# A change to a kernel

A Trainium2 kernel in Tile. Each change is traced through the code before it is run; then its result is given, and at the end why.

## The inputs

From the reference program:

~~~python
D_MODEL = 1024
BATCH = 1
SEQ = 1024
DEPTH = 1
DEC_BATCH = 8
DEC_SEQ = 1
PAST_LEN = 8192
PAGE_SIZE = 128
GDN_HEADS = 4
GDN_HEAD_DIM = 128
GDN_WIDTH = GDN_HEADS * GDN_HEAD_DIM
CONV_W = 4
GDN_CHUNK = 64
S5_WIDTH = D_MODEL - GDN_WIDTH
S5_GROUP = 16
S5_GROUPS = S5_WIDTH // S5_GROUP
S5_STATE = 64
MIX_WIDTH = GDN_WIDTH + S5_WIDTH
D_FF = 4 * D_MODEL
N_PROJ = 3 * GDN_WIDTH + GDN_WIDTH + 2 * GDN_HEADS + S5_WIDTH
DN_ALPHA = (2.0 * DEPTH) ** 0.25
DN_BETA = (8.0 * DEPTH) ** -0.25
NORM_EPS = 1e-6
kernel_name = "hymba_gdn_s5_deepnorm_step"
_first_inputs = setup_inputs
~~~

The reference program's inputs, by name, type and shape:

~~~text
x_prompt: float32 [1, 1024, 1024]
x_sample: float32 [8, 1, 1024]
state_gdn: float32 [1, 8, 4, 128, 128]
state_conv: float32 [1, 8, 3, 1536]
state_ssm_re: float32 [1, 8, 32, 64]
state_ssm_im: float32 [1, 8, 32, 64]
w_in: float32 [1, 1024, 2568]
w_conv: float32 [1, 4, 1536]
gdn_a_log: float32 [1, 4]
gdn_dt_bias: float32 [1, 4]
gdn_norm_w: float32 [1, 128]
s5_a_re: float32 [1, 32, 64]
s5_a_im: float32 [1, 32, 64]
s5_b_re: float32 [1, 32, 64, 16]
s5_b_im: float32 [1, 32, 64, 16]
s5_c_re: float32 [1, 32, 16, 64]
s5_c_im: float32 [1, 32, 16, 64]
s5_d: float32 [1, 512]
s5_log_dt: float32 [1, 32]
w_glu: float32 [1, 512, 512]
b_glu: float32 [1, 512]
w_out: float32 [1, 1024, 1024]
ln1_g: float32 [1, 1024]
ln1_b: float32 [1, 1024]
w_ff1: float32 [1, 1024, 4096]
w_ff2: float32 [1, 4096, 1024]
ln2_g: float32 [1, 1024]
ln2_b: float32 [1, 1024]
~~~

## The kernel

This version passes the check below. Parts that the changes do not touch are left out, as marked.

~~~python
import numpy as np
from contextlib import ExitStack
import concourse.bass as bass
import concourse.bacc as bacc
import concourse.tile as tile
from concourse import mybir
from concourse.bass_utils import run_bass_kernel_spmd
F32 = mybir.dt.float32
F32R = mybir.dt.float32r
AF = mybir.ActivationFunctionType
OP = mybir.AluOpType
PSUM = bass.MemoryType.PSUM
DRAM = bass.MemoryType.DRAM
NT = 1032
NP = 1024
BLK = [(0, 344), (344, 344), (688, 344)]
PBLK = [(0, 384), (384, 384), (768, 264)]
ALPHA = float(2.0 ** 0.25)
TWO_PI = 2.0 * np.pi
class Kernel:
    def __init__(self, ctx, tc, a):
        self.ctx, self.tc, self.nc, self.a = ctx, tc, tc.nc, a
        pool = lambda name, bufs, **k: ctx.enter_context(tc.tile_pool(name=name, bufs=bufs, **k))
        self.cp = pool("consts", 1)
        self.wp = pool("weights", 3)
        self.bp = pool("big", 16)
        self.dp = pool("scratch", 1, space=DRAM)
    def const(self, name, shape, src=None, dt=F32):
        t = self.cp.tile(shape, dt, name=name, tag=name)
        if src is not None:
            self.nc.sync.dma_start(t, self.a[src])
        return t
    def big(self, name, dt=F32, pool=None):
        return (pool or self.bp).tile([128, NT], dt, name=name, tag="big")
    def role(self, name, tag, bufs, dt=F32):
        return self.pa.tile([128, NT], dt, name=name, tag=tag, bufs=bufs)
    def cv(self, name, dt=F32):
        return self.role(name, "cv", 2, dt)
    def qk(self, name, dt=F32):
        return self.role(name, "qkv", 12, dt)
    def zt(self, name):
        return self.zp.tile([128, 384], F32, name=name, tag="zt")
    def psum(self, mm, sm, ch=0):
        if getattr(self, "ps_ctx", None):
            self.ps_ctx.close()
        self.ps_ctx = ExitStack()
        p = lambda name, n: self.ps_ctx.enter_context(
            self.tc.tile_pool(name=name, bufs=n, space=PSUM, reuse_waits="tile"))
        self.mm, self.sm = p("mm", mm), p("sm", sm)
        self.ch = p("ch", ch) if ch else None
    def psm(self, name="ps"):
        return self.sm.tile([128, 512], F32, name=name, tag="sm")
    def pch(self, name="pc"):
        return self.ch.tile([128, 512], F32, name=name, tag="ch")
    def tmp(self, name, n, dt=F32, bufs=2, p=128):
        return self.tp.tile([p, n], dt, name=name, tag=name, bufs=bufs)
    def split(self, src, hi, lo, scale=None, lo_eng=None):
        nc = self.nc
        if scale is None:
            nc.scalar.activation(hi, src, AF.Copy)
            (lo_eng or nc.vector).tensor_tensor(lo, src, hi.bitcast(F32), op=OP.subtract)
        else:
            nc.scalar.activation(hi, src, AF.Copy, scale=scale)
            nc.vector.scalar_tensor_tensor(lo, src, scale, hi.bitcast(F32), op0=OP.mult, op1=OP.subtract)
    def load_w(self, src, pool=None):
        nc = self.nc
        raw = self.wp.tile([128, 512], F32, name="wraw", tag="wraw", bufs=2)
        nc.sync.dma_start(raw, src)
        if pool is None:
            hi = self.wp.tile([128, 512], F32R, name="whi", tag="whi")
            lo = self.wp.tile([128, 512], F32R, name="wlo", tag="wlo")
        else:
            hi, lo = pool
        self.split(raw, hi, lo, lo_eng=self.wlo)
        r = lambda z: z.rearrange("p (k m) -> p k m", m=128)
        return r(hi), r(lo)
    def load_w8(self, src):
        return [self.load_w(src[:, 0:512]), self.load_w(src[:, 512:1024])]
    def dense(self, w, mov, c0, n, ps):
        self.dense_k([(w, mov, c0, n, ps)])
    def dense_k(self, units):
        nc = self.nc
        last = 4 * len(units[0][0]) - 1
        for k in range(last + 1):
            for w, mov, c0, n, ps in units:
                hi, lo = w[k // 4]
                mh, ml = mov[k]
                mh, ml = mh[:, c0:c0 + n], ml[:, c0:c0 + n]
                nc.tensor.matmul(ps, hi[:, k % 4, :], mh, start=(k == 0), stop=False)
                nc.tensor.matmul(ps, hi[:, k % 4, :], ml, start=False, stop=False)
                nc.tensor.matmul(ps, lo[:, k % 4, :], mh, start=False, stop=(k == last))
    def mmps(self, n):
        return self.mm.tile([128, 512], F32, name="mm", tag="mm")[:, :n]
    def load_x(self, k):
        raw = self.cv("xraw")
        self.nc.sync.dma_start(raw, self.a["xT"][k])
        hi, lo = self.big("xhi", F32R), self.big("xlo", F32R)
        self.split(raw, hi, lo)
        self.xs.append((hi, lo))
    def setup(self):
        nc = self.nc
        c = self.const
        wba = self.sp.tile([128, 64], F32, name="wba", tag="wba")
# ... lines 104 to 117 left out
        self.ones = c("ones", [128, 128])
        nc.vector.memset(self.ones, 1.0)
        self.onesd = c("onesd", [128, 128])
        nc.vector.memset(self.onesd, 1.0 / 1024)
        self.mhalf = c("mhalf", [128, 1])
        nc.vector.memset(self.mhalf, -0.5)
        self.phalf = c("phalf", [128, 8])
        nc.vector.memset(self.phalf, 0.5)
        self.sraw = c("sraw", [128, 12, 8])
        self.ncp = c("ncp", [128, 12, 3])
        self.w16h = c("w16h", [128, 8, 16], dt=F32R)
        w3 = wba.rearrange("p (k m) -> p k m", m=8)
        nc.scalar.activation(self.w16h[:, :, 0:8], w3, AF.Copy)
        nc.vector.tensor_tensor(self.w16h[:, :, 8:16], w3, self.w16h[:, :, 0:8].bitcast(F32), op=OP.subtract)
    def ba(self):
        nc = self.nc
        c = self.const
        ab = self.cv("ab")[:16]
        for c0, n in BLK:
            ps = self.mmps(n)[:16]
# ... lines 138 to 142 left out
        pp = self.psm()
        pt = pp[:, :64].rearrange("p (c v) -> p c v", v=8)
        for i in range(8):
            nc.tensor.matmul(pt[:, i, :], ab[:, 128 * i:128 * i + 128], self.e16, start=True, stop=True)
        nc.tensor.matmul(pp[:8, 64:72], ab[:, 1024:1032], self.e16, start=True, stop=True)
        bl = c("bl", [128, 36])
        al = c("al", [128, 36])
        nc.gpsimd.memset(bl[:, 32:36], 0.0)
        nc.gpsimd.memset(al[:, 32:36], 0.0)
        v = nc.vector
        v.tensor_copy(bl[:, :32].rearrange("p (h c) -> p h c", c=8), pt[:, :, 0:4].rearrange("p c h -> p h c"))
        v.tensor_copy(al[:, :32].rearrange("p (h c) -> p h c", c=8), pt[:, :, 4:8].rearrange("p c h -> p h c"))
        v.tensor_copy(bl[:8, 32:36], pp[:8, 64:68])
        v.tensor_copy(al[:8, 32:36], pp[:8, 68:72])
# ... lines 157 to 178 left out
        ps = self.psm()
# ... lines 180 to 198 left out
    def conv_tile(self, t):
        nc = self.nc
        w = self.load_w8(self.a["win"][t])
        raw = self.cv("craw")
        nc.gpsimd.memset(raw[:, 0:3], 0.0)
        for c0, n in BLK:
            ps = self.mmps(n)
            self.dense(w, self.xs, c0, n, ps)
            m = min(n, NP - c0)
            nc.scalar.activation(raw[:, 3 + c0:3 + c0 + m], ps[:, :m], AF.Copy)
            if m < n:
                nc.scalar.activation(self.sraw[:, t, :], ps[:, m:], AF.Copy)
        nc.gpsimd.tensor_scalar(self.ncp[:, t, :], raw[:, 1024:1027], 1.0, None, op0=OP.mult)
        out = self.qk("cx")[:, :NP]
        cw = self.wconv
        nc.scalar.activation(out, raw[:, 0:NP], AF.Copy, scale=cw[:, t, 0:1])
        for j in (1, 2, 3):
            nc.vector.scalar_tensor_tensor(out, raw[:, j:j + NP], cw[:, t, j:j + 1], out, op0=OP.mult, op1=OP.add)
        th = raw[:, 0:NP]
        nc.scalar.activation(th, out, AF.Tanh, scale=0.5)
        nc.scalar.activation(th, th, AF.Identity, bias=self.ones[:, 0:1])
        nc.gpsimd.tensor_tensor(out, th, out, op=OP.mult)
        return out
    def z_tile(self, h):
        nc = self.nc
        w = self.load_w8(self.a["win"][12 + h])
        z = self.big("mixo", pool=self.zpool)
        for c0, n in BLK:
            ps = self.mmps(n)
            self.dense(w, self.xs, c0, n, ps)
            th = self.zt("zt")[:, :n]
            nc.scalar.activation(th, ps, AF.Tanh, scale=0.5)
            nc.vector.scalar_tensor_tensor(z[:, c0:c0 + n], th, 1.0, ps, op0=OP.add, op1=OP.mult)
        return z
    def gdn_prep(self, h, q, k, v, pool):
        nc = self.nc
        V = nc.vector
        uq = []
        for half in range(2):
            p = self.psm()
            for i in range(4):
                c = 4 * half + i
                nc.tensor.transpose(p[:, 128 * i:128 * i + 128], q[:, 128 * c:128 * c + 128], self.ident)
            for i in range(4):
                hc = 8 * h + 4 * half + i
                nc.scalar.activation(self.tmp("junk", 128, bufs=1), p[:, 128 * i:128 * i + 128], AF.Square,
                                     accum_out=self.ssq[:, hc:hc + 1])
            ps = []
            for j in range(2):
                p = self.psm().rearrange("p (c w i) -> p c w i", w=2, i=128)
                ps.append(p)
                for i in range(2):
                    c = 4 * half + 2 * j + i
                    cs = slice(128 * c, 128 * c + 128)
                    nc.tensor.matmul(p[:, i, 0, :], k[:, cs], k[:, cs], start=True, stop=True)
                    nc.tensor.matmul(p[:, i, 1, :], k[:, cs], q[:, cs], start=True, stop=True)
                for i in range(2):
                    hc = 8 * h + 4 * half + 2 * j + i
                    V.scalar_tensor_tensor(self.tmp("junk", 128, bufs=1), p[:, i, 0, :], 1.0, self.ident,
                                           op0=OP.mult, op1=OP.mult, accum_out=self.ssk[:, hc:hc + 1])
            hs = slice(8 * h + 4 * half, 8 * h + 4 * half + 4)
# ... lines 260 to 270 left out
                hc = 8 * h + 4 * half + i
                nc.tensor.transpose(p[:, 128 * i:128 * i + 128], self.gc[:, hc:hc + 1].to_broadcast([128, 128]),
                                    self.ident)
            for i in range(4):
                hc = 8 * h + 4 * half + i
                V.scalar_tensor_tensor(dt[:, i, :], p[:, 128 * i:128 * i + 128], self.gc[:, hc:hc + 1],
                                       self.maskneg, op0=OP.subtract, op1=OP.min)
            nc.scalar.activation(dt, dt, AF.Exp)
            u = self.big("uq", pool=pool)[:, :NP].rearrange("p (c w i) -> p c w i", w=2, i=128)
            for cc in range(4):
                hc = 8 * h + 4 * half + cc
                V.scalar_tensor_tensor(u[:, cc], ps[cc // 2][:, cc % 2], self.s2[:, hc:hc + 1],
                                       dt[:, cc, None, :].to_broadcast([128, 2, 128]),
                                       op0=OP.mult, op1=OP.mult)
            uq.append(u)
        vn = v.rearrange("p (c d) -> p c d", d=128)
        vps = []
        for half in range(2):
            p = self.psm()
            vps.append(p)
            for i in range(4):
                c = 4 * half + i
                nc.tensor.transpose(p[:, 128 * i:128 * i + 128], v[:, 128 * c:128 * c + 128], self.ident)
        for half in range(2):
            for i in range(4):
                c = 4 * half + i
                nc.scalar.activation(vn[:, c, :], vps[half][:, 128 * i:128 * i + 128], AF.Copy,
                                     scale=self.n4[:, 8 * h + c:8 * h + c + 1])
        return vn, uq
    def gdn_invert(self, uqs):
        nc = self.nc
        V = nc.vector
        du = self.dp.tile([16, 4, 32, 32], F32, name="du", tag="du", bufs=2)
        dy = self.dp.tile([16, 4, 32, 32], F32, name="dy", tag="dy", bufs=2)
        for hi in range(2):
            for half in range(2):
                u = uqs[hi][half]
                r = (2 * hi + half) * 4
                for b in range(4):
                    s = slice(32 * b, 32 * b + 32)
                    nc.sync.dma_start(du[r:r + 4, b].rearrange("c j i -> j c i"), u[s, :, 0, s])
                nc.gpsimd.tensor_tensor(u[:, :, 0, :], u[:, :, 0, :],
                                        self.mask32[:, None, :].to_broadcast([128, 4, 128]), op=OP.mult)
        pu = self.cv("pu")[:64, :1024]
        nc.sync.dma_start(pu, du.rearrange("c b j i -> (c b) (j i)"))
        py = self.cv("py")[:64, :1024]
        nc.sync.dma_start(py, self.a["eye32"])
        u3 = pu.rearrange("p (j i) -> p j i", i=32)
        y3 = py.rearrange("p (j i) -> p j i", i=32)
        pt = self.gp.tile([64, 256], F32, name="pt", tag="pt", bufs=1)
        for i in range(31, 0, -1):
            sh = [64, i, 32 - i]
            t3 = pt[:, :i * (32 - i)].rearrange("p (j i) -> p j i", i=32 - i)
            V.tensor_tensor(t3, u3[:, 0:i, i:i + 1].to_broadcast(sh), y3[:, i:i + 1, i:].to_broadcast(sh),
                            op=OP.mult)
            V.tensor_tensor(y3[:, 0:i, i:], y3[:, 0:i, i:], t3, op=OP.subtract)
        nc.sync.dma_start(dy.rearrange("c b j i -> (c b) (j i)"), py)
        return dy
    def gdn_merge(self, uqs, dy):
        nc = self.nc
        V = nc.vector
        lo, up = slice(0, 64), slice(64, 128)
        R = range(2)
        b4 = lambda z: z.rearrange("p (c i) -> p c i", i=128)
        b64 = lambda z: z[:, :256].rearrange("p (c i) -> p c i", i=64)
        for hi in R:
            us = uqs[hi]
            y0 = self.y0
            x0, tt, x1, t64 = [], [], [], []
            for g in R:
                r = (2 * hi + g) * 4
                for b in range(4):
                    s = slice(32 * b, 32 * b + 32)
                    nc.sync.dma_start(y0[g][s, :, s], dy[r:r + 4, b].rearrange("c j i -> j c i"))
            for g in R:
                x0.append(b4(self.tmp("d2", 512)))
                for i in range(4):
                    V.transpose(x0[g][:, i, :], y0[g][:, i, :])
            ps = [b4(self.psm()) for g in R]
            for g in R:
                for i in range(4):
                    nc.tensor.matmul(ps[g][:, i, :], us[g][:, i, 0, :], x0[g][:, i, :], start=True, stop=True)
            for g in R:
                tt.append(b4(self.tmp("d2", 512)))
                nc.scalar.activation(tt[g], ps[g], AF.Copy)
            ps = [b4(self.psm()) for g in R]
            for g in R:
                for i in range(4):
                    nc.tensor.matmul(ps[g][:, i, :], tt[g][:, i, :], y0[g][:, i, :], start=True, stop=True)
            for g in R:
                for s in (lo, up):
                    V.tensor_tensor(us[g][s, :, 0, s], y0[g][s, :, s], ps[g][s, :, s], op=OP.subtract)
            ps = [b4(self.psm()) for g in R]
            for g in R:
                for i in range(4):
                    nc.tensor.transpose(ps[g][lo, i, lo], us[g][lo, i, 0, lo], self.ident[lo, lo])
            for g in R:
                x1.append(b64(self.tmp("x1", 256, p=64)))
                nc.scalar.activation(x1[g], ps[g][lo, :, lo], AF.Copy)
            ps = [b64(self.psm()) for g in R]
            for g in R:
                for i in range(4):
                    nc.tensor.matmul(ps[g][up, i, :], us[g][lo, i, 0, up], x1[g][:, i, :], start=True, stop=True)
            for g in R:
                t64.append(b64(self.tmp("t64", 256)))
                nc.scalar.activation(t64[g][up], ps[g][up], AF.Copy)
            ps = [b64(self.psm()) for g in R]
            for g in R:
                for i in range(4):
                    nc.tensor.matmul(ps[g][lo, i, :], t64[g][up, i, :], us[g][up, i, 0, up], start=True, stop=True)
            for g in R:
                nc.scalar.activation(us[g][lo, :, 0, up], ps[g][lo], AF.Copy, scale=-1.0)
    def gdn_chain(self, heads, qkv, pre, zs):
        nc = self.nc
        V = nc.vector
        S = {h: None for h in heads}
        late = None
        for c in range(8):
            cs = slice(128 * c, 128 * c + 128)
            col = {h: slice(8 * h + c, 8 * h + c + 1) for h in heads}
            u = {h: pre[h][1][c // 4][:, c % 4] for h in heads}
            kd, r, qs, w, o, ps = {}, {}, {}, {}, {}, {}
            p = self.pch()
            for i, h in enumerate(heads):
                nc.tensor.transpose(p[:, 128 * i:128 * i + 128], qkv[h][1][:, cs], self.ident)
            for i, h in enumerate(heads):
                kd[h] = self.tmp("kd", 128, bufs=3)
                nc.scalar.activation(kd[h], p[:, 128 * i:128 * i + 128], AF.Copy, scale=self.edec[:, col[h]])
            for h in heads:
                vn = pre[h][0][:, c, :]
                if c == 0:
                    r[h] = vn
                    continue
                p = self.pch()
                nc.tensor.matmul(p[:, 0:128], qkv[h][1][:, cs], S[h], start=True, stop=True)
                nc.tensor.matmul(p[:, 128:256], qkv[h][0][:, cs], S[h], start=True, stop=True)
                r[h] = self.tmp("gr", 128)
                V.scalar_tensor_tensor(r[h], p[:, 0:128], self.nege[:, col[h]], vn, op0=OP.mult, op1=OP.add)
                qs[h] = self.tmp("gqs", 128)
                nc.scalar.activation(qs[h], p[:, 128:256], AF.Copy, scale=self.egc[:, col[h]])
            for h in heads:
                p = self.pch()
                nc.tensor.matmul(p[:, 0:128], u[h][:, 0, :], r[h], start=True, stop=True)
                w[h] = self.tmp("gw", 128)
                V.tensor_copy(w[h], p[:, 0:128])
            for h in heads:
                ps[h] = p = self.pch()
                nc.tensor.matmul(p[:, 0:128], kd[h], w[h], start=True, stop=True)
                nc.tensor.matmul(p[:, 128:256], u[h][:, 1, :], w[h], start=True, stop=True)
            for h in heads:
                S2 = self.tmp("gS%d" % (h % 2), 128)
                if c:
                    V.scalar_tensor_tensor(S2, S[h], self.egl[:, col[h]], ps[h][:, 0:128], op0=OP.mult, op1=OP.add)
                else:
                    V.tensor_copy(S2, ps[h][:, 0:128])
                S[h] = S2
            for h in heads:
                o[h] = self.tmp("go", 128, bufs=4)
                if c:
                    V.tensor_tensor(o[h], ps[h][:, 128:256], qs[h], op=OP.add)
                else:
                    V.tensor_copy(o[h], ps[h][:, 128:256])
            if late:
                late()
            def late(c=c, cs=cs, col=col, o=o):
                p = self.pch()
                for i, h in enumerate(heads):
                    nc.tensor.transpose(p[:, 128 * i:128 * i + 128], o[h], self.ident)
                for i, h in enumerate(heads):
                    V.scalar_tensor_tensor(zs[h][:, cs], p[:, 128 * i:128 * i + 128], self.gnw, zs[h][:, cs],
                                           op0=OP.mult, op1=OP.mult)
            for h in heads:
                sso = self.tmp("sso", 1)
                nc.scalar.activation(self.tmp("junk", 128, bufs=1), o[h], AF.Square, accum_out=sso)
                nc.gpsimd.tensor_scalar(sso, sso, 1.0 / 128, self.cq[:, col[h]], op0=OP.mult, op1=OP.add)
                nc.gpsimd.tensor_tensor(sso, sso, self.mhalf[:, 0:1], op=OP.pow)
# ... lines 447 to 452 left out
    def gdn_sample(self, zs):
        nc = self.nc
        V = nc.vector
        arena = self.qk("arena")
        used = [0]
        def c(name, shape):
            n = int(np.prod(shape[1:]))
            z = arena[:shape[0], used[0]:used[0] + n]
            used[0] += n
            assert used[0] <= NT
            if len(shape) == 3:
                z = z.rearrange("p (a b) -> p a b", b=shape[2])
            if len(shape) == 4:
                z = z.rearrange("p (a b c) -> p a b c", b=shape[2], c=shape[3])
            return z
# ... lines 468 to 470 left out
        for j in range(4):
            src = hist[:, :, j, :] if j < 3 else self.sraw
            dst = y if j == 0 else t
            V.tensor_tensor(dst, src, cw[:, :, j:j + 1].to_broadcast([128, 12, 8]), op=OP.mult)
            if j:
# ... lines 476 to 493 left out
        nc.tensor.matmul(rn, self.ones[:64, :], rd, start=True, stop=True)
        qk = c("qk_s", [128, 32, 2])
        V.tensor_tensor(qk[:, :, 0], x2[:, 32:64], rn[:, 32:64], op=OP.mult)
        V.scalar_tensor_tensor(qk[:, :, 1], x2[:, 0:32], float(128 ** -0.5), rn[:, 0:32], op0=OP.mult, op1=OP.mult)
        dg = c("dg_s", [8, 2, 4, 8])
        egs = c("egs", [8, 4])
# ... lines 500 to 508 left out
        t32 = c("t32_s", [128, 32])
        V.tensor_tensor(t32, qk[:, :, 0], qk[:, :, 1], op=OP.mult)
        p2 = self.psm()
        nc.tensor.matmul(p2[:, 0:32], self.ones, t32, start=True, stop=True)
        s0 = []
        prow = self.qk("prow")[:, :NP].rearrange("p (a e) -> p a e", e=128)
        pb = [self.psm().rearrange("p (a e) -> p a e", e=128) for _ in range(2)]
        for p in pb:
            V.memset(p, 0.0)
        for h in range(4):
            s = self.big("s0")[:, :NP].rearrange("p (b e) -> p b e", e=128)
            nc.sync.dma_start(s, self.a["sgdn"][h])
            s0.append(s)
            for b in range(8):
                r = 32 * (b % 4)
                nc.tensor.matmul(pb[h // 2][r:r + 2, 2 * (h % 2) + b // 4, :], qk[:, 8 * h + b, :], s[:, b, :],
                                 start=True, stop=True)
        for i in range(2):
# ... lines 527 to 561 left out
        rows = self.zp.tile([96, 384], F32R, name="rows", tag="zt")[:, :256]
# ... lines 563 to 579 left out
    def s5_params(self):
        nc = self.nc
        V, G = nc.vector, nc.gpsimd
        sp = self.sp
        C = lambda name, shape, src=None: self._s5c(name, shape, src)
        are, aim, ldt = C("are", [128, 32], "are"), C("aim", [128, 32], "aim"), C("ldt", [128, 32], "ldt")
        self.h0 = C("h0", [128, 32, 8], "h0")
# ... lines 587 to 598 left out
        V.tensor_tensor(er, are, dt, op=OP.mult)
# ... lines 600 to 602 left out
        MAGIC = 12582912.0
# ... lines 604 to 617 left out
        def renorm(a, b):
            V.tensor_tensor(t1, a, a, op=OP.mult)
            V.tensor_tensor(t2, b, b, op=OP.mult)
            V.tensor_tensor(t1, t1, t2, op=OP.add)
            V.tensor_scalar(m, t1, -0.5, 1.5, op0=OP.mult, op1=OP.add)
            V.tensor_tensor(a, a, m, op=OP.mult)
            V.tensor_tensor(b, b, m, op=OP.mult)
        def cmul(o, a, b, w1, w2, nb=None):
            (orr, oi), (ar, ai), (br, bi) = o, a, b
            V.tensor_tensor(w1, ar, br, op=OP.mult)
            V.tensor_tensor(w2, ai, bi, op=OP.mult)
            V.tensor_tensor(orr, w1, w2, op=OP.subtract)
            V.tensor_tensor(w1, ar, bi, op=OP.mult)
            V.tensor_tensor(w2, ai, br, op=OP.mult)
            V.tensor_tensor(oi, w1, w2, op=OP.add)
# ... lines 633 to 639 left out
        w1, w2 = (sp.tile([128, 32, 16], F32, name="w5", tag="t5", bufs=3) for _ in range(2))
# ... lines 641 to 649 left out
        V.tensor_tensor(t1, are, are, op=OP.mult)
# ... lines 651 to 686 left out
    def _s5c(self, name, shape, src=None):
        t = self.sp.tile(shape, F32, name=name, tag=name, bufs=1)
        if src is not None:
            self.nc.sync.dma_start(t, self.a[src])
        return t
    def stmp(self, name, n):
        return self.sp.tile([128, n], F32, name=name, tag=name, bufs=2)
    def u_tiles(self, ts):
        units, out = [], []
        for t in ts:
            w = self.load_w8(self.a["win"][16 + t])
            for b, (c0, n) in enumerate(BLK):
                units.append((w, self.xs, c0, n, (self.mmps(n) if t == ts[0] else self.psm()[:, :n])))
        return units
    def u_evac(self, ts, units):
        nc = self.nc
        dus = []
        for i, t in enumerate(ts):
# ... lines 705 to 713 left out
            du = self.dp.tile([128, NT], F32, name="us", tag="us", bufs=4)
# ... lines 715 to 717 left out
    def u_tile(self, t):
        units = self.u_tiles([t])
        for u in units:
            self.dense_k([u])
        return self.u_evac([t], units)[0]
    def s5_part(self, t, du):
        nc = self.nc
        V, G = nc.vector, nc.gpsimd
# ... lines 726 to 729 left out
        sb = lambda name, shape, bufs=1: sp.tile(shape, F32, name=name, tag=name, bufs=bufs)
        U = sb("U", [128, 4, 144], 2)
# ... lines 732 to 739 left out
        def load(name, src, sg=None):
            z = sb(name, [128, 4, 16], 2)
            nc.sync.dma_start(z, self.a[src][:, gs, :])
            if sg is not None:
                G.tensor_scalar(z, z, sg, None, op0=OP.mult)
            return z
# ... lines 746 to 758 left out
        sh = [128, 4, 8, 16]
        lr = lambda a, b: self.lpr[:, gs, a:b, None].to_broadcast([128, 4, b - a, 16])
        li = lambda a, b: self.lpi[:, gs, a:b, None].to_broadcast([128, 4, b - a, 16])
        bc = lambda z, k: z[:, :, None, :].to_broadcast([128, 4, k, 16])
        t5 = lambda: sb("t5", [128, 4, 8, 16], 3)
        nat, tm = t5(), t5()
        V.tensor_tensor(nat, lr(0, 8), bc(Bb, 8), op=OP.mult)
# ... lines 766 to 787 left out
        MT = sb("MT", [128, 4, 128], 2)
        G.memset(MT, 0.0)
        kt = sp.tile([16, 4, 128], F32, name="kt", tag="t5", bufs=3)
# ... lines 791 to 796 left out
        for s in range(8):
            nc.sync.dma_start(MT[16 * (7 - s):16 * (7 - s) + 16, :, 16 * s:128], kt[:, :, 0:128 - 16 * s])
        cs, sn = sb("cs", sh), sb("sn", sh)
        hi = lambda i: self.phi[i][:, gs, :, None].to_broadcast(sh)
        lo = lambda i: self.plo[i][:, gs, None, :].to_broadcast(sh)
        tm = t5()
        V.tensor_tensor(cs, hi(0), lo(0), op=OP.mult)
        G.tensor_tensor(tm, hi(1), lo(1), op=OP.mult)
        V.tensor_tensor(cs, cs, tm, op=OP.subtract)
        tm = t5()
        V.tensor_tensor(sn, hi(0), lo(1), op=OP.mult)
        G.tensor_tensor(tm, hi(1), lo(0), op=OP.mult)
# ... lines 809 to 822 left out
        for j in range(2):
# ... lines 824 to 838 left out
            nc.scalar.activation(self.glast[:, g0 + 2 * j:g0 + 2 * j + 2], b2[:, :, 127], AF.Copy)
            nc.scalar.activation(Hc[:, :, 128:136], self.h0[:, g0 + 2 * j:g0 + 2 * j + 2, :], AF.Copy)
            y = self.psm()[:, :272].rearrange("p (g m) -> p g m", m=136)
            for i in range(2):
# ... lines 843 to 850 left out
        for s in range(8):
            nc.sync.dma_start(yv[s], ge[16 * s:16 * s + 16, :, 0:128])
        nc.sync.dma_start(self.ysd[t // 2][rows, NP:NT].rearrange("(g c) b -> c g b", c=16), ge[0:16, :, 128:136])
    def s5_states(self):
        nc = self.nc
        V = nc.vector
        C = lambda name, shape: self._s5c(name, shape)
        ps = self.psm()
# ... lines 859 to 863 left out
        w = self.sp.tile([128, 32, 8], F32, name="ssmw", tag="t5", bufs=3)
        ih0 = self.sp.tile([128, 32, 8], F32, name="ih0", tag="t5", bufs=3)
        nc.sync.dma_start(ih0, self.a["h0s"])
        V.tensor_scalar(ih0, ih0, self.sgn, None, op0=OP.mult)
        V.tensor_tensor(w, self.lpr[:, :, 1:2].to_broadcast([128, 32, 8]), self.h0, op=OP.mult)
        V.tensor_tensor(self.hinS, self.hinS, w, op=OP.add)
        V.tensor_tensor(w, self.lpi[:, :, 1:2].to_broadcast([128, 32, 8]), ih0, op=OP.mult)
        V.tensor_tensor(self.hinS, self.hinS, w, op=OP.add)
        nc.sync.dma_start(self.a["ssm_s"], self.hinS)
    def glu(self):
        nc = self.nc
        V = nc.vector
        ys = []
        raws = []
        for t in range(4):
            raw = self.big("ysr")
            nc.sync.dma_start(raw, self.ysd[t])
            nc.scalar.activation(raw, raw, AF.Gelu_apprx_tanh)
            hi, lo = self.big("ysh", F32R), self.big("ysl", F32R)
            self.split(raw, hi, lo)
            ys.append((hi, lo))
            raws.append(raw)
        for n_ in range(4):
            w = [self.load_w(self.a["wglu"][n_])]
            for c0, n in PBLK:
                ps = self.mmps(n)
                self.dense(w, ys, c0, n, ps)
                th = self.zt("zt")[:, :n]
                nc.scalar.activation(th, ps, AF.Tanh, scale=0.5, bias=self.bgh[:, n_:n_ + 1])
                rw = raws[n_][:, c0:c0 + n]
                V.scalar_tensor_tensor(rw, th, 1.0, rw, op0=OP.add, op1=OP.mult)
        return raws
    def glu_split(self, raws):
        out = []
        for n_ in range(4):
            new = (lambda m: self.qk(m, F32R), lambda m: self.big(m, F32R, self.gp),
                   lambda m: self.big(m, F32R, self.gp), lambda m: self.cv(m, F32R))[n_]
            hi, lo = new("msh"), new("msl")
            out.append((hi, lo))
            h3, l3 = (z[:, :NP].rearrange("p (c s) -> p c s", s=8) for z in (hi, lo))
            self.split(raws[n_][:, :NP].rearrange("p (s c) -> p c s", c=128), h3, l3, scale=0.5)
            self.split(raws[n_][:, NP:NT], hi[:, NP:NT], lo[:, NP:NT], scale=0.5)
        return out
    def layer_norm(self, acc, c0, n, gi, emit):
        nc = self.nc
        V, G = nc.vector, nc.gpsimd
        cs = slice(c0, c0 + n)
        def tree(items, name):
            s = self.tmp(name, 344)[:, :n]
            s2 = self.tmp(name + "b", 344)[:, :n]
            V.tensor_tensor(s, items[0], items[1], op=OP.add)
            G.tensor_tensor(s2, items[2], items[3], op=OP.add)
            V.tensor_tensor(s, s, items[4], op=OP.add)
            V.tensor_tensor(s, s, items[5], op=OP.add)
            G.tensor_tensor(s2, s2, items[6], op=OP.add)
            V.tensor_tensor(s, s, items[7], op=OP.add)
            V.tensor_tensor(s, s, s2, op=OP.add)
            return s
# ... lines 922 to 924 left out
        ds, sqs = [], None
        s2 = self.tmp("lnq", 344, bufs=1)[:, :n]
        for i in range(8):
            d = acc[i][:, cs]
            V.tensor_tensor(d, d, mean, op=OP.subtract)
            if i == 0:
                nc.scalar.activation(s2, d, AF.Square)
            else:
                sq = self.tmp("lnsq", 344)[:, :n]
                nc.scalar.activation(sq, d, AF.Square)
                (G if i % 2 else V).tensor_tensor(s2, s2, sq, op=OP.add)
            ds.append(d)
        pv = self.psm()
# ... lines 938 to 940 left out
            m = min(128, n - 128 * j)
            nc.tensor.matmul(pv[:m, j:j + 1], s2[:, 128 * j:128 * j + m], self.onesd[:, 0:1], start=True, stop=True)
            V.tensor_scalar(rs[:m, j:j + 1], pv[:m, j:j + 1], 1e-6, None, op0=OP.add)
            G.tensor_tensor(rs[:m, j:j + 1], rs[:m, j:j + 1], self.mhalf[:m, 0:1], op=OP.pow)
        rb = self.psm()[:, :n]
        for j in range(nch):
            m = min(128, n - 128 * j)
            nc.tensor.transpose(rb[:, 128 * j:128 * j + m], rs[:m, j:j + 1].to_broadcast([m, 128]),
                                self.ident[:m, :m])
        for i in range(8):
            x = self.zt("lnx")[:, :n]
            V.tensor_tensor(x, ds[i], rb, op=OP.mult)
            emit(i, x, self.lnp[:, gi, i:i + 1], self.lnp[:, gi + 1, i:i + 1])
    def run(self):
        nc, tc = self.nc, self.tc
        V, G = nc.vector, nc.gpsimd
        pool = lambda name, bufs, **k: tc.tile_pool(name=name, bufs=bufs, reuse_waits="tile", **k)
        self.pa = self.ctx.enter_context(pool("phase", 1, side="right"))
        self.ysd = self.dp.tile([4, 128, NT], F32, name="ysd", tag="ysd")
        self.xs = []
        self.wlo = nc.gpsimd
        self.psum(3, 5)
        sp_ctx = pool("s5", 1)
        self.sp = sp_ctx.__enter__()
        w = []
        ps = []
        for t in (0, 1):
            w.append([None, None])
        units = []
        w[0][0] = self.load_w(self.a["win"][16][:, 0:512])
        self.load_x(0)
        w[1][0] = self.load_w(self.a["win"][17][:, 0:512])
        for k in (1, 2, 3):
            self.load_x(k)
        w[0][1] = self.load_w(self.a["win"][16][:, 512:1024])
        self.load_x(4)
        w[1][1] = self.load_w(self.a["win"][17][:, 512:1024])
        for k in (5, 6, 7):
            self.load_x(k)
        for t in (0, 1):
            for c0, n in BLK:
                units.append((w[t], self.xs, c0, n, (self.mmps(n) if t == 0 else self.psm()[:, :n])))
        self.setup()
        self.bgh = self.const("bgh", [128, 4])
        V.tensor_scalar(self.bgh, self.bglu, 0.5, None, op0=OP.mult)
        self.jmat = self.const("jmat", [128, 128], "jmat")
        self.s5_params()
        self.dense_k(units)
        dus = self.u_evac((0, 1), units)
        self.ba()
        qkv, zs = {}, {}
        conv = lambda h: [self.conv_tile(4 * p + h) for p in range(3)]
        for t in range(4):
            self.s5_part(2 * t, dus[t])
            if t < 2:
                dus.append(self.u_tile(2 + t))
            self.s5_part(2 * t + 1, dus[t])
            qkv[t] = conv(t)
        self.s5_states()
        sp_ctx.__exit__(None, None, None)
        self.psum(2, 3, 3)
        self.zp = self.ctx.enter_context(pool("common", 4))
        z_ctx = pool("zs", 4)
        self.zpool = z_ctx.__enter__()
        with pool("gdn", 4) as self.gp:
            self.tp = self.gp
            self.y0 = [self.gp.tile([128, 4, 128], F32, name="y0%d" % i, tag="y0%d" % i, bufs=1) for i in range(2)]
            for y in self.y0:
                G.memset(y, 0.0)
            prep = lambda pair, pl: {h: self.gdn_prep(h, *qkv[h], pl) for h in pair}
            pre = prep((0, 1), self.gp)
            uq = [pre[h][1] for h in (0, 1)]
            dy = self.gdn_invert(uq)
            for h in range(4):
                zs[h] = self.z_tile(h)
            pre.update(prep((2, 3), self.bp))
            uq2 = [pre[h][1] for h in (2, 3)]
            dy2 = self.gdn_invert(uq2)
            self.gdn_merge(uq, dy)
            self.gdn_chain((0, 1), qkv, pre, zs)
            raws = self.glu()
            self.gdn_merge(uq2, dy2)
            mixs = self.glu_split(raws)
            self.gdn_sample(zs)
            self.gdn_chain((2, 3), qkv, pre, zs)
            acc = self.out1(mixs)
        mixo = self.mixo(zs)
        z_ctx.__exit__(None, None, None)
        self.lp = self.ctx.enter_context(pool("big2", 1))
        self.tp = self.lp
        self.wlo = nc.vector
        self.psum(5, 3)
        x1 = self.out2(mixo, acc)
        self.ff(acc, x1)
    def slot(self, name, pool, tag, bufs):
        return pool.tile([128, NT], F32R, name=name, tag=tag, bufs=bufs)
    def x1slot(self, name, which):
        if which == "L":
            return self.slot(name, self.lp, "x1", 6)
        return {"Q": self.qk, "C": self.cv, "B": self.big}[which](name, F32R)
    def mixo(self, zs):
        out = []
        for h in range(4):
            hi, lo = self.big("moh", F32R), self.big("mol", F32R)
            self.split(zs[h], hi, lo, scale=0.5)
            out.append((hi, lo))
        return out
    def out1(self, mixs):
        nc = self.nc
        acc = []
        for n_ in range(8):
            w = [self.load_w(self.a["wout"][1, n_])]
            ac = self.big("acc")
            for c0, n in BLK:
                ps = self.mmps(n)
                self.dense(w, mixs, c0, n, ps)
                xr = self.zt("xr")[:, :n]
                nc.sync.dma_start(xr, self.a["xT"][n_][:, c0:c0 + n])
                nc.vector.scalar_tensor_tensor(ac[:, c0:c0 + n], xr, ALPHA, ps,
                                               op0=OP.mult, op1=OP.add)
            acc.append(ac)
        return acc
    def resident(self, src, slots):
        ws = []
        for n_ in range(8):
            z = slots[n_]
            ws.append([self.load_w(src[n_], pool=(z[:, 0:512], z[:, 512:1024]))])
        return ws
    def out2(self, mixo, acc):
        nc = self.nc
        V, G = nc.vector, nc.gpsimd
        ws = self.resident(self.a["wout"][0], [self.qk("wr", F32R) for _ in range(8)])
        x1 = []
        for b, (c0, n) in enumerate(BLK):
            for n_ in range(8):
                ps = self.mmps(n)
                self.dense(ws[n_], mixo, c0, n, ps)
                V.tensor_tensor(acc[n_][:, c0:c0 + n], acc[n_][:, c0:c0 + n], ps, op=OP.add)
            slots = [self.x1slot("x1", w) for w in ("QQQQCC", "LLLLLL", "BBBBBB")[b]]
# ... lines 1080 to 1082 left out
            def emit(i, x, g, bb):
                nc.scalar.activation(x, x, AF.Identity, scale=g, bias=bb)
                hi, lo = xb[i]
                V.tensor_copy(hi, x)
                G.tensor_tensor(lo, x, hi.bitcast(F32), op=OP.subtract)
                V.tensor_scalar(acc[i][:, c0:c0 + n], x, ALPHA, None, op0=OP.mult)
            self.layer_norm(acc, c0, n, 0, emit)
        return x1
    def ff(self, acc, x1):
        nc = self.nc
        V, G = nc.vector, nc.gpsimd
        cnt = 0
        for gr in range(8):
            hs = []
            for f in range(4):
                w = self.load_w8(self.a["wff1"][4 * gr + f])
                hh, hl = ((self.qk(m, F32R) if cnt % 5 < 4 else self.slot(m, self.lp, "h", 2)) for m in ("hh", "hl"))
                cnt += 1
                hs.append((hh, hl))
# ... lines 1102 to 1110 left out
            if gr < 7:
                for n_ in range(8):
                    w = [self.load_w(self.a["wff2"][gr, n_])]
                    for c0, n in BLK:
                        ps = self.mmps(n)
                        self.dense(w, hs, c0, n, ps)
                        V.tensor_tensor(acc[n_][:, c0:c0 + n], acc[n_][:, c0:c0 + n], ps, op=OP.add)
            else:
                ws = self.resident(self.a["wff2"][gr], [self.x1slot("wr", w) for w in "QQQQLLLL"])
                for c0, n in BLK:
# ... lines 1121 to 1124 left out
                    def emit(i, x, g, b):
                        nc.scalar.activation(x, x, AF.Identity, scale=g, bias=b)
                        nc.sync.dma_start(self.a["yT"][i][:, c0:c0 + n], x)
                    self.layer_norm(acc, c0, n, 2, emit)
def _layout(inp):
    f = lambda n: np.asarray(inp[n])
    o = {}
    x = np.concatenate([f("x_prompt")[0], f("x_sample")[:, 0]], axis=0)
    o["xT"] = x.T.reshape(8, 128, NT)
    w = f("w_in")[0]
    def tiles(w, kt):
        k, n = w.shape
        return w.reshape(k // (128 * kt), kt, 128, n // 128, 128).transpose(0, 3, 2, 1, 4).reshape(
            k // (128 * kt), n // 128, 128, kt * 128)
    o["win"] = tiles(np.concatenate([w[:, :2048], w[:, 2056:]], axis=1), 8)[0]
    o["wba"] = w[:, 2048:2056].reshape(8, 128, 8).transpose(1, 0, 2).reshape(128, 64)
    o["wglu"] = tiles(f("w_glu")[0], 4)[0]
    o["wout"] = tiles(f("w_out")[0], 4)
    o["wff1"] = tiles(f("w_ff1")[0], 8)[0]
    o["wff2"] = tiles(f("w_ff2")[0], 4)
    o["wconv"] = f("w_conv")[0].reshape(4, 12, 128).transpose(2, 1, 0)
    o["hist"] = f("state_conv")[0].reshape(8, 3, 12, 128).transpose(3, 2, 1, 0)
    rep = lambda v: np.broadcast_to(np.concatenate([np.repeat(v, 8), v]), (128, 36))
    o["dtb"] = rep(f("gdn_dt_bias")[0])
    o["alog"] = rep(f("gdn_a_log")[0])
    o["gnw"] = f("gdn_norm_w")[0].reshape(128, 1)
    o["bglu"] = f("b_glu")[0].reshape(4, 128).T
    o["lnp"] = np.stack([f(n)[0].reshape(8, 128).T for n in ("ln1_g", "ln1_b", "ln2_g", "ln2_b")], axis=1)
    o["sgdn"] = f("state_gdn")[0].transpose(1, 2, 0, 3)
    two = lambda p, q: np.concatenate([p, q], axis=0)
    are, aim = f("s5_a_re")[0].T, f("s5_a_im")[0].T
    o["are"], o["aim"] = two(are, are), two(aim, aim)
    o["ldt"] = np.broadcast_to(f("s5_log_dt")[0], (128, 32))
    br, bi = (f(n)[0].transpose(1, 0, 2) for n in ("s5_b_re", "s5_b_im"))
    o["bnat"], o["bswp"] = two(br, bi), two(bi, br)
    cr, ci = (f(n)[0].transpose(2, 0, 1) for n in ("s5_c_re", "s5_c_im"))
    o["cnat"], o["cswp"] = two(cr, ci), two(ci, cr)
    hr, hi = (f(n)[0].transpose(2, 1, 0) for n in ("state_ssm_re", "state_ssm_im"))
    o["h0"], o["h0s"] = two(hr, hi), two(hi, hr)
    d = f("s5_d")[0].reshape(32, 16)
    dsk = np.zeros((16, 32, 16), np.float32)
    dsk[np.arange(16), :, np.arange(16)] = d.T
    o["dsk"] = dsk
    i = np.arange(128)
    o["ident"] = np.eye(128)
    o["tri"] = i[:, None] <= i[None, :]
    o["maskneg"] = np.where(i[:, None] <= i[None, :], 0.0, -200.0)
    o["mask32"] = i[:, None] // 32 < i[None, :] // 32
    o["e16"] = np.concatenate([np.eye(8), np.eye(8)], axis=0)
    o["e96"] = np.concatenate([np.eye(32)] * 3, axis=0)
    o["eye32"] = np.broadcast_to(np.eye(32).reshape(1, 1024), (64, 1024))
    j = np.zeros((128, 128))
    j[np.arange(64, 128), np.arange(64)] = -1.0
    j[np.arange(64), np.arange(64, 128)] = 1.0
    o["jmat"] = j
    return {k: np.ascontiguousarray(v, dtype=np.float32) for k, v in o.items()}
_OUT = {"yT": (8, 128, NT), "gdn_p": (4, 128, 128), "conv_p": (128, 12, 3), "ssm_p": (128, 32),
        "gdn_s": (4, 128, 8, 128), "conv_s": (128, 12, 3, 8), "ssm_s": (128, 32, 8)}
def build(nc, arrays):
    a = {k: nc.dram_tensor("in_" + k, v.shape, F32, kind="ExternalInput").ap() for k, v in arrays.items()}
    for k, s in _OUT.items():
        a[k] = nc.dram_tensor("out_" + k, s, F32, kind="ExternalOutput").ap()
    with tile.TileContext(nc, schedule_with_timeline_sim=True) as tc:
        with ExitStack() as ctx:
            k = Kernel(ctx, tc, a)
            k.run()
            k.ps_ctx.close()
def finish(r):
    yT = np.asarray(r["yT"]).reshape(1024, NT)
    y = yT.T
    conv_p = np.asarray(r["conv_p"]).transpose(2, 1, 0).reshape(1, 1, 3, 1536)
    conv_s = np.asarray(r["conv_s"]).transpose(3, 2, 1, 0).reshape(1, 8, 3, 1536)
    sp = np.asarray(r["ssm_p"])
    ss = np.asarray(r["ssm_s"])
    c = np.ascontiguousarray
    return (c(y[None, :NP]), c(y[NP:, None]), np.asarray(r["gdn_p"])[None, None], c(conv_p),
            c(sp[:64].T)[None, None], c(sp[64:].T)[None, None],
            c(np.asarray(r["gdn_s"]).transpose(2, 0, 1, 3))[None], c(conv_s),
            c(ss[:64].transpose(2, 1, 0))[None], c(ss[64:].transpose(2, 1, 0))[None])
def kernel(**inputs):
    arrays = _layout(inputs)
    nc = bacc.Bacc("TRN2", target_bir_lowering=False, num_devices=1)
    build(nc, arrays)
    r = run_bass_kernel_spmd(nc, [{"in_" + k: v for k, v in arrays.items()}], core_ids=[0])
    return finish({k: r.results[0]["out_" + k] for k in _OUT})
~~~

## The check

Each version is built for the chip and then run in the instruction-level simulator with its race detector on. The run must end, and the outputs must be finite and agree with the reference within bounds. A version can fail by a data race, a semaphore race, a deadlock, NaN or inf, wrong values, a read of memory that it has not written, or a refusal by the build. The simulator fills memory that was never written with NaN and refuses most reads of bytes that still belong to an earlier tile. Tile gives a tile its slot at its first write; tiles of one tag take their slots in the order in which the code first writes them, while other ready work may be reordered; a deadlock over slots is found when the kernel is built.

## Change 1, to the kernel above

~~~diff
--- before.py
+++ after.py
@@ -222,20 +222,19 @@
     def z_tile(self, h):
         nc = self.nc
         w = self.load_w8(self.a["win"][12 + h])
-        z = self.big("mixo", pool=self.zpool)
         for c0, n in BLK:
             ps = self.mmps(n)
             self.dense(w, self.xs, c0, n, ps)
             th = self.zt("zt")[:, :n]
             nc.scalar.activation(th, ps, AF.Tanh, scale=0.5)
-            nc.vector.scalar_tensor_tensor(z[:, c0:c0 + n], th, 1.0, ps, op0=OP.add, op1=OP.mult)
-        return z
+            nc.vector.scalar_tensor_tensor(th, th, 1.0, ps, op0=OP.add, op1=OP.mult)
+            nc.sync.dma_start(self.zd[h][:, c0:c0 + n], th)
     def gdn_prep(self, h, q, k, v, pool):
         nc = self.nc
         V = nc.vector
         uq = []
         for half in range(2):
-            p = self.psm()
+            p = self.pch()
             for i in range(4):
                 c = 4 * half + i
                 nc.tensor.transpose(p[:, 128 * i:128 * i + 128], q[:, 128 * c:128 * c + 128], self.ident)
@@ -286,7 +285,7 @@
         vn = v.rearrange("p (c d) -> p c d", d=128)
         vps = []
         for half in range(2):
-            p = self.psm()
+            p = self.pch()
             vps.append(p)
             for i in range(4):
                 c = 4 * half + i
@@ -300,9 +299,9 @@
     def gdn_invert(self, uqs):
         nc = self.nc
         V = nc.vector
-        du = self.dp.tile([16, 4, 32, 32], F32, name="du", tag="du", bufs=2)
-        dy = self.dp.tile([16, 4, 32, 32], F32, name="dy", tag="dy", bufs=2)
-        for hi in range(2):
+        du = self.dp.tile([32, 4, 32, 32], F32, name="du", tag="du")
+        dy = self.dp.tile([32, 4, 32, 32], F32, name="dy", tag="dy")
+        for hi in range(4):
             for half in range(2):
                 u = uqs[hi][half]
                 r = (2 * hi + half) * 4
@@ -311,22 +310,22 @@
                     nc.sync.dma_start(du[r:r + 4, b].rearrange("c j i -> j c i"), u[s, :, 0, s])
                 nc.gpsimd.tensor_tensor(u[:, :, 0, :], u[:, :, 0, :],
                                         self.mask32[:, None, :].to_broadcast([128, 4, 128]), op=OP.mult)
-        pu = self.cv("pu")[:64, :1024]
+        pu = self.cv("pu")[:, :1024]
         nc.sync.dma_start(pu, du.rearrange("c b j i -> (c b) (j i)"))
-        py = self.cv("py")[:64, :1024]
+        py = self.cv("py")[:, :1024]
         nc.sync.dma_start(py, self.a["eye32"])
         u3 = pu.rearrange("p (j i) -> p j i", i=32)
         y3 = py.rearrange("p (j i) -> p j i", i=32)
-        pt = self.gp.tile([64, 256], F32, name="pt", tag="pt", bufs=1)
+        pt = self.gp.tile([128, 256], F32, name="pt", tag="pt", bufs=1)
         for i in range(31, 0, -1):
-            sh = [64, i, 32 - i]
+            sh = [128, i, 32 - i]
             t3 = pt[:, :i * (32 - i)].rearrange("p (j i) -> p j i", i=32 - i)
             V.tensor_tensor(t3, u3[:, 0:i, i:i + 1].to_broadcast(sh), y3[:, i:i + 1, i:].to_broadcast(sh),
                             op=OP.mult)
             V.tensor_tensor(y3[:, 0:i, i:], y3[:, 0:i, i:], t3, op=OP.subtract)
         nc.sync.dma_start(dy.rearrange("c b j i -> (c b) (j i)"), py)
         return dy
-    def gdn_merge(self, uqs, dy):
+    def gdn_merge(self, uqs, dy, h0):
         nc = self.nc
         V = nc.vector
         lo, up = slice(0, 64), slice(64, 128)
@@ -338,7 +337,7 @@
             y0 = self.y0
             x0, tt, x1, t64 = [], [], [], []
             for g in R:
-                r = (2 * hi + g) * 4
+                r = (2 * (h0 + hi) + g) * 4
                 for b in range(4):
                     s = slice(32 * b, 32 * b + 32)
                     nc.sync.dma_start(y0[g][s, :, s], dy[r:r + 4, b].rearrange("c j i -> j c i"))
@@ -956,6 +955,7 @@
         V, G = nc.vector, nc.gpsimd
         pool = lambda name, bufs, **k: tc.tile_pool(name=name, bufs=bufs, reuse_waits="tile", **k)
         self.pa = self.ctx.enter_context(pool("phase", 1, side="right"))
+        self.zd = self.dp.tile([4, 128, NT], F32, name="zd", tag="zd")
         self.ysd = self.dp.tile([4, 128, NT], F32, name="ysd", tag="ysd")
         self.xs = []
         self.wlo = nc.gpsimd
@@ -1000,32 +1000,28 @@
         sp_ctx.__exit__(None, None, None)
         self.psum(2, 3, 3)
         self.zp = self.ctx.enter_context(pool("common", 4))
-        z_ctx = pool("zs", 4)
-        self.zpool = z_ctx.__enter__()
-        with pool("gdn", 4) as self.gp:
+        with pool("gdn", 8) as self.gp:
             self.tp = self.gp
             self.y0 = [self.gp.tile([128, 4, 128], F32, name="y0%d" % i, tag="y0%d" % i, bufs=1) for i in range(2)]
             for y in self.y0:
                 G.memset(y, 0.0)
-            prep = lambda pair, pl: {h: self.gdn_prep(h, *qkv[h], pl) for h in pair}
-            pre = prep((0, 1), self.gp)
-            uq = [pre[h][1] for h in (0, 1)]
+            pre = {h: self.gdn_prep(h, *qkv[h], self.gp) for h in range(4)}
+            uq = [pre[h][1] for h in range(4)]
             dy = self.gdn_invert(uq)
             for h in range(4):
-                zs[h] = self.z_tile(h)
-            pre.update(prep((2, 3), self.bp))
-            uq2 = [pre[h][1] for h in (2, 3)]
-            dy2 = self.gdn_invert(uq2)
-            self.gdn_merge(uq, dy)
+                self.z_tile(h)
+            for h in range(4):
+                zs[h] = self.big("zs")
+                nc.sync.dma_start(zs[h], self.zd[h])
+            self.gdn_merge(uq[0:2], dy, 0)
             self.gdn_chain((0, 1), qkv, pre, zs)
             raws = self.glu()
-            self.gdn_merge(uq2, dy2)
+            self.gdn_merge(uq[2:4], dy, 2)
             mixs = self.glu_split(raws)
             self.gdn_sample(zs)
             self.gdn_chain((2, 3), qkv, pre, zs)
             acc = self.out1(mixs)
-        mixo = self.mixo(zs)
-        z_ctx.__exit__(None, None, None)
+            mixo = self.mixo(zs)
         self.lp = self.ctx.enter_context(pool("big2", 1))
         self.tp = self.lp
         self.wlo = nc.vector
@@ -1041,7 +1037,8 @@
     def mixo(self, zs):
         out = []
         for h in range(4):
-            hi, lo = self.big("moh", F32R), self.big("mol", F32R)
+            new = self.big if h < 3 else self.qk
+            hi, lo = new("moh", F32R), new("mol", F32R)
             self.split(zs[h], hi, lo, scale=0.5)
             out.append((hi, lo))
         return out
@@ -1172,7 +1169,7 @@
     o["mask32"] = i[:, None] // 32 < i[None, :] // 32
     o["e16"] = np.concatenate([np.eye(8), np.eye(8)], axis=0)
     o["e96"] = np.concatenate([np.eye(32)] * 3, axis=0)
-    o["eye32"] = np.broadcast_to(np.eye(32).reshape(1, 1024), (64, 1024))
+    o["eye32"] = np.broadcast_to(np.eye(32).reshape(1, 1024), (128, 1024))
     j = np.zeros((128, 128))
     j[np.arange(64, 128), np.arange(64)] = -1.0
     j[np.arange(64), np.arange(64, 128)] = 1.0
~~~

### Trace

1. Hunks in order.
 - `z_tile`: the `zpool` tile goes; the result lands in `th` (tag zt) and is sent by DMA to `self.zd[h]`.
 - `gdn_prep`: two `psm()` calls become `pch()`.
 - `gdn_invert`: one call for four heads; `du`, `dy` become [32,4,32,32], one buffer each; `pu`, `py`, `pt` become 128 partitions.
 - `gdn_merge`: `h0` enters the row index.
 - `run`: new DRAM tile `zd`; pool zs removed; pool gdn 4 to 8; `zs[h]` is now a bp "big" tile loaded from `zd`; `mixo` moves inside the gdn pool.
 - `mixo`: head 3 takes `self.qk`.
 - `_layout`: `eye32` has 128 rows.

2. `z_tile`. `scalar_tensor_tensor(th, th, 1.0, ps, ...)` has one SBUF input, one PSUM input, and an output over the first input. Can the in-place write spoil an unread element? Output and `th` have the same address pattern with no shift, and a PSUM operand rules out the two-port mode that splits a tensor in halves. Each element is read before its own write. The DMA reads SBUF and writes DRAM, which is legal.

3. Contents of `zd`. BLK covers 0..344, 344..688, 688..1032, so all 1032 columns of each head are written before `dma_start(zs[h], self.zd[h])` in program order. Could the load overtake the stores? The Trainium skill's DMA page says two DMAs on one queue are not ordered and a completion semaphore is needed. `zd` is a pool tile, so its write-then-read dependency is tracked and receives that wait. `ysd` has the same form. Closed by allocation from `self.dp`.

4. `gdn_invert` indices. hi=0, half=0 gives r=0; hi=1, half=1 gives r=12; hi=3, half=1 gives r=28, rows 28..31 of 32. `(c b)` is 32*4=128 rows, matching `pu[:, :1024]` and the new `eye32` of (128, 1024). `sh=[128,i,32-i]`: at i=31 it is 31x1, at i=16 it is 16x16=256 elements (the whole width of `pt`), at i=1 it is 1x31. All 128 partitions of `dy` are stored. The `mask32` multiplication follows the DMAs that read the same diagonal blocks, a tracked write-after-read.

5. `gdn_merge`. With h0=0, r is 0,4 then 8,12; with h0=2, r is 16,20 then 24,28. These match step 4, since `uq[2:4]` are heads 2 and 3. The off-diagonal part of `y0` remains zero from the memset. `dy` stays live until the second merge; with one allocation per tag no second tile competes.

6. PSUM. `self.psum(2, 3, 3)` is eight banks. In `gdn_prep` each half takes one `ch` tile, then two `sm` tiles in `ps` that stay live to `u`, and another `p` for the gate transposes whose allocation is in the omitted lines. `vps` takes two `ch` tiles out of three. Nothing printed in this function holds a `ch` tile across another that waits on it. All four preps come before the chains. Within a chain the largest set held at once is `ps` for two heads; the third serves `late`, after the `ps` readers in program order.

7. gp "big" with 8 buffers. Four heads times two halves is 8 tiles. `glu_split` wants 4 more, after `gdn_chain((0, 1))`, the last reader of the four tiles of heads 0 and 1. Those release first, so the four requests are met while heads 2 and 3 keep theirs.

8. Space. Removed: zs 4*4128 bytes. Added: gdn 4*4128 bytes. `pt`, `pu`, `py` keep their per-partition bytes. The peak is unchanged.

9. bp "big", 16 buffers. `xs` holds 16 until the last `dense` of `z_tile(3)`; the `zs` loads come after it. Would they wait on something behind them? `z_tile` itself needs no bp slot, so no cycle arises. Then zs 4 plus 12 in `glu` (ysr, ysh, ysl by four) is 16. After `glu`, 8 split tiles release, so `s0` takes 4. In `out1`, `acc` takes 8: 4 free plus 4 from `raws` after `glu_split`; zs 4, s0 4, acc 8 is 16.

10. `mixo`. acc 8 and zs 4 leave 4 slots once `s0` is done. Heads 0 and 1 take them. After their splits `zs[0]` and `zs[1]` release, and head 2 takes those. Head 3 in bp would need two slots with only `zs[2]` free while `zs[3]` is being read, a real cycle; the `qk` choice avoids it. In `out2` the third block's "BBBBBB" needs 6: two are free from `zs[2]`, `zs[3]`, and the six `mo` tiles release after the dense products of that block, which precede it.

11. qkv tag, 12 buffers. First stage: 12 conv tiles. After chain (0,1), 6 release; `msh`/`msl` take 2, `arena` and `prow` 2. After chain (2,3) and `out1` all drain, so head 3's `moh`/`mol` take 2 and `wr` takes 8: 10 used. Block 0 of `out2` then asks "QQQQCC", four more, total 14 against 12. Before the change it was 8+4=12. Is this a cycle?

12. The two `mo` and eight `wr` tiles are last read by the dense products of block 2, later in code than the x1 writes of block 0. Two Q tiles get slots, and the third waits for block 2's matmuls. What do those need? `mm` banks (5), `ws`, `mixo`, and the add into `acc[n_][:, c0:c0 + n]`. None reads x1. The blocked `emit` copies may fill the 4 zt buffers with `x`, and hold `rb` in `sm`; the dense products take neither. The adds of blocks 1 and 2 touch columns 344..1031 of `acc`, while `emit` in block 0 writes columns 0..343: disjoint.

13. So dense work of blocks 1 and 2 may go ahead of the waiting copies, since ready work may be reordered while first writes within one tag keep their order. After the last block 2 matmul the `mo` and `wr` tiles release, and the third and fourth Q tiles follow. The wait graph has no cycle, provided dependencies in `acc` go by region and a waiting copy does not hold back later ready vector work. Lines 1080 to 1082, which pack x1, are left out; the count of slots stands without them.

14. Scope and names. `mixo` runs inside the gdn pool and uses only bp, qk and `split`, which take nothing from gp. `zpool` has no remaining printed reader. `self.tp` is reset to `lp` afterwards.

15. Weighing. Indices, contents, banks and bytes close. The riskiest new access is the read of `zd` into `zs[h]`, closed by the DRAM tile's tracked dependency. The remaining exposure is the 14-against-12 demand of step 11: it stalls block 0's x1 but resolves through block 2's independent matmuls. Forecast: pass, with deadlock at build as the chief alternative.

Verdict before the run: it passes the check (chance of passing: 66 in 100).

### Result

The version passed the check.

## Why change 1 passed

A near version deadlocked:

~~~text
DeadlockException: Deadlock detected!
Tile mol_6638 (needed by I-6640, InstTensorScalarPtr from kernel.py::64) is waiting for a slot of tag 'big' of pool 'big' (bufs=16); all of that tag's slots are held by acc_6191, acc_6246, acc_6301, acc_6356, acc_6411, acc_6466, acc_6521, acc_6576, moh_6625, moh_6629, moh_6633, moh_6637, mol_6626, mol_6630, mol_6634, zs_4448.
Tile wraw_7583 (needed by I-7584, InstDMACopy from kernel.py::68) is waiting for a slot of tag 'wraw' (without tag= or offset=, a tile's tag is its name) of pool 'weights' (bufs=2); all of that tag's slots are held by wraw_7476, wraw_7577.
[cut]
~~~

From that version to this one:

~~~diff
--- before.py
+++ after.py
@@ -1038,5 +1038,6 @@
         out = []
         for h in range(4):
-            hi, lo = self.big("moh", F32R), self.big("mol", F32R)
+            new = self.big if h < 3 else self.qk
+            hi, lo = new("moh", F32R), new("mol", F32R)
             self.split(zs[h], hi, lo, scale=0.5)
             out.append((hi, lo))
~~~

The change moves the four `zs` tiles out of their own pool into `bp` by `zs[h] = self.big("zs")`, a tag with 16 buffers. When `mixo` starts, `acc` holds 8 and `zs` holds 4, so 4 slots are free.

Heads 0 and 1 take those 4. Their splits are the last readers of `zs[0]` and `zs[1]`, and those 2 slots go to head 2. After head 2 only the slot of `zs[2]` comes free, while head 3 needs a `moh` and a `mol`. `split` writes `lo` by reading `src`, so `zs[3]` cannot be released before `mol` has a slot.

The line that keeps it right is `new = self.big if h < 3 else self.qk`: head 3's pair goes to the qkv tag, and the big tag peaks at 8 + 6 + 2 = 16.

The near version lacked it. Its message lists 8 `acc`, 4 `moh`, 3 `mol` and `zs_4448` as the holders, with `mol_6638` waiting; `zs_4448` is likely `zs[3]`. The `wraw_7583` wait is likely downstream of that.

The rule comes from the message and the stated slot behaviour: a tile gets its slot at its first write, and a slot whose release needs that same write closes a cycle when no other slot of the tag is free or can come free. The near version gives no program. How the passing version behaves on a chip is not run.

The trace in hindsight. The forecast was right. Step 10 decided it: 8 `acc` and 4 `zs` leave 4 slots, and head 3 in `bp` would be "a real cycle"; the near version's message shows that cycle with the same holders. 

Step 15 ranks the `zd` read as riskiest, although the near failure sat in step 10's slots.

The pass settles the open doubt of steps 11 to 13: a demand of 2 + 8 + 4 = 14 on 12 qkv slots did not deadlock the build. Those steps rested on left-out packing lines in `out2` and on a proviso about how `acc` dependencies are kept. Steps 6 and 8 could not see every allocation in `gdn_prep`.

To carry over. When tiles move from a pool of their own into a shared tag, recount that tag at the point where each old tile is read while its replacements are first written. The last one needs slots for all its outputs before its own slot comes free.
